# A change to a kernel

A Trainium2 kernel in raw Bass. Each change is traced through the code before it is run; then its result is given, and at the end why.

## The inputs

From the reference program:

~~~python
D_MODEL = 1024
BATCH = 1
SEQ = 2048
DEPTH = 1
DEC_BATCH = 8
DEC_SEQ = 16
PAST_LEN = 256
CHUNK = 64
LEFT_CHUNKS = 8
LEFT_CONTEXT = LEFT_CHUNKS * CHUNK
MIX_WIDTH = D_MODEL
HEAD_DIM = 64
ATT_WIDTH = MIX_WIDTH // 2
RWKV_WIDTH = MIX_WIDTH - ATT_WIDTH
ATT_HEADS = ATT_WIDTH // HEAD_DIM
RWKV_HEADS = RWKV_WIDTH // HEAD_DIM
MAX_REL_DIST = 128
DECAY_LORA = 64
ICLR_LORA = 64
RMS_EPS = 1e-6
GN_EPS = 64e-5
ATT_COLS = 4 * ATT_WIDTH
RWKV_SHIFT_COLS = 3 * RWKV_WIDTH + DECAY_LORA + ICLR_LORA
IN_COLS = ATT_COLS + RWKV_SHIFT_COLS + RWKV_WIDTH
kernel_name = 'hymba_chunkattn_rwkv7_stream_step'
F32 = jnp.float32
_drawn_inputs = setup_inputs
def setup_inputs(seed: int = 0) -> dict:
    key = jax.random.key(seed)
    ks = jax.random.split(key, 24)
    n = lambda i, shape: jax.random.normal(ks[i], shape, F32)
    win = min(LEFT_CONTEXT, PAST_LEN)
    return {
        'x_prompt': n(0, (BATCH, SEQ, D_MODEL)),
        'x_sample': n(1, (DEC_BATCH, DEC_SEQ, D_MODEL)),
        'cache_attn_k': n(2, (DEPTH, DEC_BATCH, ATT_HEADS, win, HEAD_DIM)),
        'cache_attn_v': n(3, (DEPTH, DEC_BATCH, ATT_HEADS, win, HEAD_DIM)),
        'state_rwkv_wkv': 0.1 * n(4, (DEPTH, DEC_BATCH, RWKV_HEADS, HEAD_DIM, HEAD_DIM)),
        'state_rwkv_shift': n(5, (DEPTH, DEC_BATCH, 1, RWKV_SHIFT_COLS)),
        'norm_gain': 1.0 + 0.05 * n(6, (DEPTH, D_MODEL)),
        'w_in': n(7, (DEPTH, D_MODEL, IN_COLS)) * D_MODEL ** -0.5,
        'q_norm_gain': 1.0 + 0.05 * n(8, (DEPTH, HEAD_DIM)),
        'k_norm_gain': 1.0 + 0.05 * n(9, (DEPTH, HEAD_DIM)),
        'rel_pos_bias': 0.1 * n(10, (DEPTH, ATT_HEADS, 2 * MAX_REL_DIST + 1)),
        'shift_mix': jax.random.uniform(ks[11], (DEPTH, RWKV_SHIFT_COLS), F32),
        'decay_base': jax.random.uniform(ks[12], (DEPTH, RWKV_WIDTH), F32, -6.0, -1.0),
        'decay_lora_up': 0.1 * n(13, (DEPTH, DECAY_LORA, RWKV_WIDTH)),
        'iclr_base': 0.1 * n(14, (DEPTH, RWKV_WIDTH)),
        'iclr_lora_up': n(15, (DEPTH, ICLR_LORA, RWKV_WIDTH)) * ICLR_LORA ** -0.5,
        'key_remove_scale': 0.85 + 0.05 * n(16, (DEPTH, RWKV_WIDTH)),
        'key_iclr_scale': 1.0 + 0.05 * n(17, (DEPTH, RWKV_WIDTH)),
        'bonus_scale': 0.1 * n(18, (DEPTH, RWKV_HEADS, HEAD_DIM)),
        'out_norm_gain': 1.0 + 0.05 * n(19, (DEPTH, RWKV_WIDTH)),
        'out_norm_bias': 0.01 * n(20, (DEPTH, RWKV_WIDTH)),
        'w_out': n(21, (DEPTH, MIX_WIDTH, D_MODEL)) * MIX_WIDTH ** -0.5,
    }
def setup_inputs(seed=0):
    import zlib
    import numpy as np
    out = dict(_drawn_inputs(seed))
    spreads = {}
    factors = {'q_norm_gain': 8.0, 'rel_pos_bias': 8.0, 'out_norm_gain': 3.085, 'out_norm_bias': 23.124}
    for name, (base, spread) in spreads.items():
        noise = np.random.default_rng([zlib.crc32(name.encode()), seed]).standard_normal(out[name].shape)
        drawn = base * np.exp(spread * noise) if base else spread * noise
        out[name] = __import__('jax').numpy.asarray(drawn.astype(out[name].dtype))
    for name, factor in factors.items():
        out[name] = (out[name] * factor).astype(out[name].dtype)
    return out
~~~

## The kernel

This version passes the check below. Parts that the changes do not touch are left out, as marked.

~~~python
import math
from contextlib import ExitStack
import concourse.bass as bass
from concourse import mybir
F32 = mybir.dt.float32
F32R = mybir.dt.float32r
ACT = mybir.ActivationFunctionType
ALU = mybir.AluOpType
AX_X = mybir.AxisListType.X
P = 128
D = 1024
KT = D // P
HD = 64
H = 8
# ... lines 15 to 38 left out
    return dram.rearrange("b s d -> (b s) d")
def clear_semaphores(nc, held):
    with nc.Block() as block:
        @block.gpsimd
        def _(pool):
            numbers = sorted(sem.num for sem in held)
            first = numbers[0]
            for now, after in zip(numbers, numbers[1:] + [None]):
                if after != now + 1:
                    pool.sem_clear(range(first, now + 1))
                    first = after
SHARED_W = 37376
AT_X, AT_W, AT_XT, AT_RAW, AT_TEMP = 0, 16384, 24576, 28672, 30720
AT_XS0, AT_CONSTS = AT_XT, AT_XT + SHIFT_COLS
AT_XS1, AT_PARAMS, AT_GATE_X = AT_W, AT_W + 2 * D, AT_W + 4 * D
AT_SPARE = AT_W + 4 * D - AW - P
SHIFT_W0, GT = 4, 4
SIZES = (4, 4, 3, 3, 3)
XS_BLOCKS, V_BLOCKS = (0, 1, 2, 3, 4, 5, 6, 7, 12), (8, 9, 10, 11)
XS_TILES = len(XS_BLOCKS)
def shift_units():
    units = []
    for g, n in enumerate(SIZES):
        blocks, values = [(g, c, None) for c in range(XS_TILES)], [(g, None, a) for a in range(n)]
        at = 5 if g == 0 else 0
        units += blocks[:at]
        for i in range(n):
            units += [blocks[at + i], values[i]]
        units += blocks[at + n:]
    return units
SHIFT_UNITS = shift_units()
def shift_stores(j, before):
    return sum(q % 2 == j for q, (g, c, a) in enumerate(SHIFT_UNITS[:before]) if c is not None)
class Shared:
    def __init__(self, nc, ctx):
        self.nc = nc
        self.base = (nc.sbuf_base + 31) // 32 * 32
        ctx.enter_context(nc.sbuf_tensor("slab", [P, SHARED_W], F32))
        def sem(name):
            return ctx.enter_context(nc.semaphore("n_" + name))
        self.shift_w_hi, self.shift_w_lo, self.shift_x_hi, self.shift_x_lo = (sem("shift_" + n) for n in ("w_hi", "w_lo", "x_hi", "x_lo"))
        self.shift_w_loaded, self.shift_x_loaded = [sem(f"shift_w_loaded{i}") for i in range(2)], sem("shift_x_loaded")
        self.xs_loaded, self.params_loaded = [sem(f"xs_loaded{i}") for i in range(2)], sem("params_loaded")
        self.consts_loaded = sem("consts_loaded")
        self.gate_w_loaded, self.gate_x_loaded = [[sem(f"{n}{i}") for i in range(2)] for n in ("gate_w_loaded", "gate_x_loaded")]
        self.gate_w_hi, self.gate_w_lo = sem("gate_w_hi"), sem("gate_w_lo")
        self.gate_x_hi, self.gate_x_lo = sem("gate_x_hi"), sem("gate_x_lo")
        self.out_w_loaded, self.out_w_hi, self.out_w_lo = [sem(f"out_w_loaded{i}") for i in range(4)], sem("out_w_hi"), sem("out_w_lo")
        self.g_loaded, self.o_loaded = [[sem(f"{n}{i}") for i in range(2)] for n in ("g_loaded", "o_loaded")]
        self.z_first_hi, self.z_first_lo = sem("z_first_hi"), sem("z_first_lo")
        self.silu_ready, self.z_ready = sem("silu_ready"), sem("z_ready")
        self.k_stored, self.v_stored, self.new_stored, self.att_stored = (sem(n + "_stored") for n in ("k", "v", "new", "att"))
        self.v_stored_by_token = sem("v_stored_by_token")
        self.xs_stored, self.shift_stored = [sem(f"xs_stored{i}") for i in range(2)], sem("shift_stored")
        self.o_stored, self.wkv_stored, self.y_stored = sem("o_stored"), sem("wkv_stored"), [sem(f"y_stored{i}") for i in range(2)]
        self.raw = [self.place(f"raw{i}", [P, KT, P], AT_RAW + i * D) for i in range(2)]
        self.shift_x = self.place("shift_x", [P, 4, KT, P], AT_XT)
        self.shift_w_first = [self.place("shift_w_" + n, [P, SHIFT_W0, KT, P], AT_W + i * SHIFT_W0 * D, F32R) for i, n in enumerate(("hi", "lo"))]
        self.shift_x_first = [self.place("shift_x_" + n, [P, KT, GT, P], AT_X + (2 * i + 1) * GT * D, F32R) for i, n in enumerate(("hi", "lo"))]
        self.xs = [self.place(f"xs{i}", [P, XS_TILES, P], w) for i, w in enumerate((AT_XS0, AT_XS1))]
        self.consts, self.params = self.place("consts", [P, CONST_W], AT_CONSTS), self.place("params", [P, PARAMS_W], AT_PARAMS)
        self.gate_w = [self.place("gate_w_" + n, [P, 2, KT, AW], AT_X + i * KT * D, F32R) for i, n in enumerate(("hi", "lo"))]
        self.gate_x = [self.place("gate_x_" + n, [P, KT, P], AT_GATE_X + i * D, F32R) for i, n in enumerate(("hi", "lo"))]
        self.out_w = [self.place("out_w_" + n, [P, KT, D], AT_X + i * KT * D, F32R) for i, n in enumerate(("hi", "lo"))]
        self.z_gate, self.z_att, self.z = ([self.place(f"{n}{i}", [P, 2, AW], AT_TEMP + (2 * m + i) * D) for i in range(2)]
                                           for m, n in enumerate(("z_gate", "z_att", "z")))
    def place(self, name, shape, word, dt=F32):
        assert word + math.prod(shape[1:]) <= SHARED_W
        return self.nc.alloc_sbuf_tensor_at(name, shape, dt, offset=self.base + 4 * word)
RING = SLOTS + 1
GAIN_AT, QK_GAIN_AT, FAR_AT, K_GAIN_AT, ATT_CONST_W = 0, KT, KT + 2, KT + 2 + H, KT + 2 + H + HD
def attention_phase(nc, io, shared):
    with ExitStack() as ctx:
        def sb(name, shape, dt=F32):
            return ctx.enter_context(nc.sbuf_tensor("a_" + name, shape, dt))
        held = []
        def sem(name):
            held.append(ctx.enter_context(nc.semaphore("a_" + name)))
            return held[-1]
        def bank(name, n=1):
# ... lines 119 to 124 stand in the diff
            return shared.place("a_" + name, shape, word, dt)
        w_hi, w_lo = (at(n, [P, KT, QKV], AT_X + i * KT * QKV, F32R) for i, n in enumerate(("w_hi", "w_lo")))
        x_tok = at("x", [P, D], AT_XT)
        xT = [at(f"xT{i}", [P, KT, P], word) for i, word in enumerate((AT_RAW, AT_RAW + D, AT_XT + D))]
        x_hi, x_lo = ([sb(f"x_{n}0", [P, KT, P], F32R), at(f"x_{n}1", [P, KT, P], AT_XT + (2 + i) * D, F32R)]
                      for i, n in enumerate(("hi", "lo")))
        stage = at("stage", [P, 3 * QKV], AT_TEMP)
        probs = [stage[:, i * PAIR_W:(i + 1) * PAIR_W].rearrange("p (e w) -> p e w", e=2) for i in range(2)]
        pT = stage[:, 2 * PAIR_W:3 * PAIR_W].rearrange("p (e j n) -> p e j n", e=2, j=SLOTS)
        ident = sb("ident", [P, P])
        consts = sb("consts", [P, ATT_CONST_W])
        gainT, k_gain = consts[:, GAIN_AT:GAIN_AT + KT], consts[:, K_GAIN_AT:K_GAIN_AT + HD]
        old_bias, new_bias = sb("old_bias", [P, H, OLD]), sb("new_bias", [P, H, P])
        qk, qk_sq_out = at("qk", [P, 2, AW], AT_TEMP + 3 * QKV), at("qk_sq", [P, AW], AT_TEMP + 3 * QKV + 2 * AW)
        k_out = sb("k_out", [P, AW])
        qT = [sb("qT0", [P, NP, P]), at("qT1", [P, NP, P], AT_TEMP + 3 * QKV + 3 * AW)]
        rstd, row = sb("rstd", [P, DEC + 1]), sb("row", [P, P])
        kT = sb("kT", [P, NP, RING, P])
        v = sb("v", [P, RING, AW])
        kT_words, v_words = kT[:].rearrange("p c r n -> p (c r n)"), v[:].rearrange("p r n -> p (r n)")
        w_raw = [words[:, i * QKV:(i + 1) * QKV] for words, n in ((stage, 3), (kT_words, 2), (v_words, 2)) for i in range(n)]
        RAWS = len(w_raw)
        oT, o_tok = sb("oT", [P, NP, P]), sb("o", [P, H, HD])
        small = sb("small", [P, 80])
        sumsq, logms, eps = (small[:, i:i + 1] for i in range(3))
        neg_max = [small[:, 4 + 2 * i:6 + 2 * i] for i in range(2)]
        row_sum = [small[:, 8 + 8 * i:16 + 8 * i] for i in range(2)]
        row_inv = small[:, 24:32]
        qk_ss, qk_rstd = small[:, 32:48], small[:, 48:64]
        ps_proj, ps_s, ps_p, ps_turn, ps_out = bank("proj"), bank("s", 3), bank("p", 2), bank("turn"), bank("out")
        ps_old = ps_s[:, 0:2 * OLD].rearrange("p (e n) -> p e n", e=2)
        ps_new = ps_s[:, 2 * OLD:2 * WIN].rearrange("p (e n) -> p e n", e=2)
        ps_newest = ps_s[:, 2 * WIN:2 * WIN + 2 * P].rearrange("p (e n) -> p e n", e=2)
        consts_loaded, bias_loaded, bias_less, bias_ready = sem("consts_loaded"), sem("bias_loaded"), sem("bias_less"), sem("bias_ready")
        ident_zero, ident_ready, eps_ready, mask_zero = sem("ident_zero"), sem("ident_ready"), sem("eps_ready"), sem("mask_zero")
        w_loaded = [sem(f"w_loaded{i}") for i in range(RAWS)]
        w_hi_ready, w_lo_ready = sem("w_hi_ready"), sem("w_lo_ready")
        x_loaded, xT_loaded = sem("x_loaded"), [sem(f"xT_loaded{i}") for i in range(3)]
        x_sumsq, x_logms, x_rstd = sem("x_sumsq"), sem("x_logms"), sem("x_rstd")
        rstd_stored, row_loaded, x_by_row, x_normed, xT_stored = sem("rstd_stored"), sem("row_loaded"), sem("x_by_row"), sem("x_normed"), sem("xT_stored")
        x_hi_ready, x_lo_ready = sem("x_hi_ready"), sem("x_lo_ready")
        proj_ready, proj_read = sem("proj_ready"), sem("proj_read")
        qk_sq, qk_summed, qk_logms = sem("qk_sq"), sem("qk_summed"), sem("qk_logms")
        qk_rstd_ready, qk_scaled, k_kept = sem("qk_rstd"), sem("qk_scaled"), sem("k_kept")
        qk_turned, qkT_ready = sem("qk_turned"), sem("qkT_ready")
        new_biased, old_biased = sem("new_biased"), sem("old_biased")
        new_scored, scored, max_ready = sem("new_scored"), sem("scored"), sem("max_ready")
        p_ready, p_turned, pT_ready, pv_done = sem("p_ready"), sem("p_turned"), sem("pT_ready"), sem("pv_done")
        oT_ready, o_turned = sem("oT_ready"), sem("o_turned")
        inv_ready, out_ready, out_stored = sem("inv_ready"), sem("out_ready"), shared.att_stored
        k_stored, v_stored, new_stored = shared.k_stored, shared.v_stored, shared.new_stored
        xp, xs = rows_of(io["x_prompt"], D), rows_of(io["x_sample"], D)
        ctx.callback(clear_semaphores, nc, held)
        block = ctx.enter_context(nc.Block())
        def x_rows(n):
            return xs if n == DEC else xp[n * P:(n + 1) * P, :]
        def first_slot(t):
            return max(SLOTS - 1 - t, 0)
        def ring(t, j):
            return (t - (SLOTS - 1) + j) % RING
        @block.sync
        def _(sp):
            def load_x(n):
                wait(sp, x_sumsq, n)
                sp.dma_start(x_tok[:], x_rows(n)).then_inc(x_loaded, 16)
            def load_xT(n):
                wait(sp, xT_stored, 16 * (n - 2))
                sp.dma_start(xT[n % 3][:], io["x_T"][n]).then_inc(xT_loaded[n % 3], 16)
            def store_rstd(n):
                sp.wait_ge(x_rstd, n + 1)
                sp.dma_start(io["rstd"][n].rearrange("(p o) -> p o", o=1), rstd[:, n:n + 1]).then_inc(rstd_stored, 16)
            def load_row(n):
                sp.wait_ge(rstd_stored, 16 * (n + 1))
                wait(sp, x_by_row, n)
                sp.dma_start(row[:], io["rstd"][n].rearrange("(o p) -> o p", o=1).broadcast_to([P, P])).then_inc(row_loaded, 16)
            def load_w(k):
                wait(sp, w_lo_ready, k - RAWS + 1)
                sp.dma_start(w_raw[k % RAWS], io["w_in"][0, k * P:(k + 1) * P, 0:QKV]).then_inc(w_loaded[k % RAWS], 16)
            def store_xT(n):
                sp.wait_ge(x_normed, n + 1)
# ... lines 205 to 233 left out
            sp.wait_ge(mask_zero, 1)
            sp.dma_start(old_bias[:, :, FAR:OLD], io["near_bias"][:, :, 0:P]).then_inc(bias_loaded, 16)
# ... lines 236 to 270 left out
        def _(pool):
            nc.gpsimd.memset(ident[:], 0.0).then_inc(ident_zero, 1)
            pool.wait_ge(ident_zero, 1)
            nc.gpsimd.affine_select(out=ident[:], in_=ident[:], compare_op=ALU.not_equal, fill=1.0, base=0,
                                    pattern=[[-1, P]], channel_multiplier=1).then_inc(ident_ready, 1)
            nc.gpsimd.memset(old_bias[:], 0.0).then_inc(mask_zero, 1)
# ... lines 277 to 280 left out
            def norm_x(n):
                pool.wait_ge(row_loaded, 16 * (n + 1))
                pool.wait_ge(x_lo_ready, n + 1)
                by_token = row[:].rearrange("p (o n) -> p o n", o=1).broadcast_to([P, KT, P])
                nc.gpsimd.tensor_tensor(xT[n % 3][:], xT[n % 3][:], by_token, ALU.mult).then_inc(x_by_row, 1)
                pool.wait_ge(x_by_row, n + 1)
                gain = gainT.rearrange("p (k o) -> p k o", o=1).broadcast_to([P, KT, P])
                nc.gpsimd.tensor_tensor(xT[n % 3][:], xT[n % 3][:], gain, ALU.mult).then_inc(x_normed, 1)
            def keep_k(n):
                pool.wait_ge(qk_scaled, 2 * n + 2)
                wait(pool, k_stored, 16 * (n - 12))
                gain = k_gain.rearrange("p (o d) -> p o d", o=1).broadcast_to([P, H, HD])
                nc.gpsimd.tensor_tensor(k_out[:].rearrange("p (h d) -> p h d", h=H),
                                        qk[:, 1, :].rearrange("p (h d) -> p h d", h=H), gain, ALU.mult).then_inc(k_kept, 1)
            pool.wait_ge(mask_zero, 1)
# ... lines 296 to 298 left out
            far = consts[:, FAR_AT:FAR_AT + H].rearrange("p (h o) -> p h o", o=1).broadcast_to([P, H, P])
# ... lines 300 to 305 left out
            nc.gpsimd.tensor_tensor(old_bias[:, :, FAR:OLD], old_bias[:, :, FAR:OLD], far, ALU.subtract).then_inc(bias_less, 1)
            pool.wait_ge(bias_less, 2)
            nc.gpsimd.memset(old_bias[CH:P, :, 0:CH], MASKED).then_inc(bias_ready, 1)
# ... lines 309 to 321 left out
        def _(act):
# ... lines 323 to 364 left out
            def read_qT(n):
                act.wait_ge(qk_turned, 2 * n + 1)
                wait(act, scored, NP * (n - 1))
                nc.scalar.activation(qT[n % 2][:], ps_turn[:].rearrange("p (c n) -> p c n", c=NP), ACT.Copy,
                                     scale=consts[:, QK_GAIN_AT:QK_GAIN_AT + 1]).then_inc(qkT_ready, 1)
            def read_kT(n):
                act.wait_ge(qk_turned, 2 * n + 2)
                wait(act, scored, NP * (n - 1))
                nc.scalar.activation(kT[:, :, n % RING, :], ps_turn[:].rearrange("p (c n) -> p c n", c=NP), ACT.Copy,
# ... lines 374 to 457 left out
        def _(dve):
# ... lines 459 to 471 left out
            def scale_qk(n, g):
                dve.wait_ge(qk_rstd_ready, 2 * n + g + 1)
                r = qk_rstd[:, g * H:(g + 1) * H].rearrange("p (h o) -> p h o", o=1).broadcast_to([P, H, HD])
                x = qk[:, g, :].rearrange("p (h d) -> p h d", h=H)
                nc.vector.tensor_tensor(x, x, r, ALU.mult).then_inc(qk_scaled, 1)
            def bias_and_max(t, c):
# ... lines 478 to 483 left out
                if lo * P < OLD:
                    nc.vector.scalar_tensor_tensor(out=out[:, :, lo * P:OLD], in0=ps_old[:, :, lo * P:OLD], scalar=SCALE,
                                                   in1=old_bias[:, 2 * c:2 * c + 2, lo * P:OLD], op0=ALU.mult,
# ... lines 487 to 494 left out
            def normalise(t):
# ... lines 496 to 498 left out
                inv = row_inv.rearrange("p (h o) -> p h o", o=1).broadcast_to([P, H, HD])
                nc.vector.tensor_tensor(o_tok[:], ps_turn[:].rearrange("p (h d) -> p h d", h=H), inv,
# ... lines 501 to 543 left out
        def _(pe):
# ... lines 545 to 553 left out
                    pe.wait_ge(w_lo_ready, k + 1)
                    for g in range(3):
                        mm = nc.tensor.matmul(ps_s[:, g * 512:(g + 1) * 512], x_hi[0][:, k, :], w_lo[:, k, g * AW:(g + 1) * AW],
                                              start=False, stop=k == KT - 1)
                        if k == KT - 1:
                            mm.then_inc(proj_ready, 1)
            def projection(n):
                for g in range(3):
                    for k in range(KT):
                        for i, (a, w) in enumerate(((x_hi, w_hi), (x_hi, w_lo), (x_lo, w_hi))):
                            if k == 0 and i == 0:
                                if g == 0:
                                    pe.wait_ge(x_hi_ready, n + 1)
                                    pe.wait_ge(x_lo_ready, n + 1)
                                if n > 1 or g > 0:
                                    pe.wait_ge(proj_read, 3 * n + g)
                            mm = nc.tensor.matmul(ps_proj[:], a[n % 2][:, k, :], w[:, k, g * AW:(g + 1) * AW],
                                                  start=(k == 0 and i == 0), stop=(k == KT - 1 and i == 2))
                            if k == KT - 1 and i == 2:
                                mm.then_inc(proj_ready, 1)
                            yield
            def turn_qk(n, g):
                pe.wait_ge(qk_scaled, 2 * n + g + 1)
                wait(pe, qkT_ready, 2 * n + g)
                if g == 0:
                    wait(pe, out_ready, n - 2)
                for c in range(NP):
                    last = nc.tensor.transpose(ps_turn[:, c * P:(c + 1) * P], qk[:, g, c * P:(c + 1) * P], ident[:])
                last.then_inc(qk_turned, 1)
            def scores(t, c):
                s, lo = NP * t + c, first_slot(t)
                if c == 0:
                    pe.wait_ge(qkT_ready, 2 * t + 2)
                    if t == 0:
                        pe.wait_ge(proj_read, 3)
                wait(pe, new_biased, s)
                wait(pe, old_biased, s - NP)
                wait(pe, pT_ready, s - 1)
                def product(e, a, b, out):
                    half, r = slice(e * HD, (e + 1) * HD), ring(t, a)
                    return nc.tensor.matmul(out, qT[t % 2][half, c, :], kT[half, c, r:r + b - a, :].rearrange("p j n -> p (j n)"),
                                            start=True, stop=True)
                product(0, SLOTS - 1, SLOTS, ps_new[:, 0, :]).then_inc(new_scored, 1)
                cut = next((j for j in range(lo + 1, SLOTS - 1) if ring(t, j) == 0), SLOTS - 1)
                for a, b in ((lo, cut), (cut, SLOTS - 1)):
                    for e in (1, 0):
                        if a < b:
                            product(e, a, b, ps_old[:, e, a * P:b * P])
                pe.wait_ge(new_scored, s + 1)
                product(1, SLOTS - 1, SLOTS, ps_new[:, 1, :]).then_inc(scored, 1)
            def turn_probs(t, c):
                s, lo = NP * t + c, first_slot(t)
                pe.wait_ge(p_ready, 2 * s + 2)
                wait(pe, pT_ready, s)
                for e in range(2):
                    for j in range(lo, SLOTS):
                        if j < SLOTS - 1:
                            nc.tensor.transpose(ps_p[:, e * 512 + j * P:e * 512 + (j + 1) * P], probs[s % 2][:, e, j * P:(j + 1) * P], ident[:])
                pe.wait_ge(new_biased, min(s + 2, NP * TILES))
                for e in range(2):
                    last = nc.tensor.transpose(ps_newest[:, e, :], probs[s % 2][:, e, OLD:WIN], ident[:])
                last.then_inc(p_turned, 1)
            def weigh_values(t, c):
                lo = first_slot(t)
                pe.wait_ge(pT_ready, NP * t + c + 1)
                if c == 0:
                    pe.wait_ge(proj_read, 3 * (t + 1))
                    wait(pe, oT_ready, t)
                for j in range(lo, SLOTS):
                    for e in range(2):
                        h = 2 * c + e
                        mm = nc.tensor.matmul(ps_out[e * HD:(e + 1) * HD, c * P:(c + 1) * P],
                                              v[:, ring(t, j), h * HD:(h + 1) * HD], pT[:, e, j, :],
                                              start=(j == lo), stop=(j == SLOTS - 1))
                mm.then_inc(pv_done, 1)
            def turn_o(t):
                pe.wait_ge(oT_ready, t + 1)
                pe.wait_ge(qkT_ready, min(2 * (t + 2), 2 * DEC) + 2)
                wait(pe, out_ready, t if t == TILES - 1 else 0)
                for c in range(NP):
# ... lines 634 to 639 stand in the diff
                for _ in range(n):
                    next(ahead, None)
            fill(3 * KT)
            turn_qk(0, 0)
            turn_qk(0, 1)
            for t in range(TILES):
                if t > 0:
                    ahead = projection(t + 1)
                scores(t, 0)
                if t > 0:
                    weigh_values(t - 1, 2)
                if t > 1:
                    turn_o(t - 2)
                if t > 0:
                    turn_probs(t - 1, 3)
                fill(24 if t > 0 else 12)
                scores(t, 1)
                if t > 0:
                    weigh_values(t - 1, 3)
                turn_probs(t, 0)
                fill(24 if t > 0 else 12)
                scores(t, 2)
                weigh_values(t, 0)
                turn_qk(t + 1, 0)
                turn_probs(t, 1)
                fill(12)
                scores(t, 3)
                weigh_values(t, 1)
                turn_qk(t + 1, 1)
                turn_probs(t, 2)
                fill(12)
            weigh_values(TILES - 1, 2)
            turn_o(TILES - 2)
            turn_probs(TILES - 1, 3)
            weigh_values(TILES - 1, 3)
            turn_o(TILES - 1)
WIDTHS = (4, 8, 16, 32, 64)
def shape_constants():
    import numpy as np
    p = np.arange(P)[:, None]
    c = np.arange(P)[None, :]
    s = p % HD
    t = np.arange(HD)[None, :]
    out = {"ident": p == c, "head_ones": p // HD == c // HD, "head_of": p // HD == np.arange(2)[None, :],
           "stream_of": s // SL == np.arange(NS // 2)[None, :],
           "stream_cols": np.broadcast_to((np.arange(NS // 2)[:, None] == t // SL).reshape(1, -1), (P, NS // 2 * HD)),
           "eye": s == t, "pairs": (s // 2 == t // 2) & (s <= t)}
    for mode, size in (("p", CH), ("s", SL)):
        same = s // size == t // size
        out[f"gram_{mode}"] = np.concatenate([same & (s < t), same & (s <= t)], 1)
        out[f"run_{mode}"] = np.broadcast_to(np.arange(PAIRS * P)[None, :] % size != 0, (P, PAIRS * P))
    out["levels"] = np.concatenate([(s // w == t // w) & (s % w >= w // 2) & (t % w < w // 2) | (s == t)
                                    for w in WIDTHS], 1)
    return {k: np.ascontiguousarray(v, np.float32) for k, v in out.items()}
PARAMS = [(name, PAIRS) for name in ("decay_base", "iclr_base", "key_remove_scale", "key_iclr_scale", "bonus_scale")]
PARAMS += [("lora", AW), ("out_norm", 2 * AW // 2)]
PARAM_AT, PARAMS_W = {}, 0
for _name, _n in PARAMS:
    PARAM_AT[_name] = (PARAMS_W, _n)
    PARAMS_W += _n
CONST_AT, CONST_W = {}, 0
for _name, _v in shape_constants().items():
    CONST_AT[_name] = (CONST_W, _v.shape[1])
    CONST_W += _v.shape[1]
SHIFT_TILES = SHIFT_COLS // P
def rwkv_projection_phase(nc, io, shared):
    with ExitStack() as ctx:
        def sb(name, shape, dt=F32):
            return ctx.enter_context(nc.sbuf_tensor("j_" + name, shape, dt))
        held = []
        def sem(name):
            held.append(ctx.enter_context(nc.semaphore("j_" + name)))
            return held[-1]
        def at(name, shape, word, dt=F32):
            return shared.place("j_" + name, shape, word, dt)
        W_PARTS = ((0, SHIFT_W0, AT_W), (4, 7, AT_TEMP), (7, SHIFT_TILES, None))
        def weights(n, i):
            parts, tensors = [], []
            for a, b, word in W_PARTS:
                size, name = (b - a) * D, f"w_{n}{a}_"
# ... lines 720 to 780 left out
        def _(sp):
# ... lines 782 to 823 left out
            sp.dma_start(v_share[:], io["shift_v"][0:1, :].broadcast_to([P, AW])).then_inc(mix_loaded, 16)
# ... lines 825 to 867 left out
        def _(pool):
# ... lines 869 to 886 left out
        def _(act):
# ... lines 888 to 964 left out
        def _(dve):
# ... lines 966 to 1008 left out
        def _(pe):
# ... lines 1010 to 1035 left out
    while any(a is not None for a in at):
        i = min((a, i) for i, a in enumerate(at) if a is not None)[1]
        at[i] = next(runs[i], None)
def rwkv_phase(nc, io, shared):
    with ExitStack() as ctx:
# ... lines 1041 to 1107 left out
        ps_level, ps_s = ctx.enter_context(nc.psum_tensor("r_ps_level", [P, NCH * 512], F32)), bank("s")
        ps_rhs, ps_y, ps_gate = bank("rhs"), bank("y"), bank("gate")
        def const(name, mode=None):
            at, n = CONST_AT[name if mode is None else f"{name}_{mode}"]
            return consts[:, at:at + n]
        ident = const("ident")
# ... lines 1114 to 1131 left out
        def spread(ap, n):
            return ap.rearrange("p (k o) -> p k o", o=1).broadcast_to([P, ap.shape[1], n])
        def repeated(ap, n):
            return ap.rearrange("p (o w) -> p o w", o=1).broadcast_to([P, n, ap.shape[1]])
# ... lines 1136 to 1159 left out
        job_written, job_read = ({n: sem(f"{n}_{what}") for n in JOBS} for what in ("written", "read"))
# ... lines 1161 to 1272 left out
        def _(sp):
# ... lines 1274 to 1406 left out
        def _(pool):
# ... lines 1408 to 1450 left out
            def back(t, u, mode):
                if mode == "s":
                    streams = const("stream_of").rearrange("p (o b q) -> p o b q", o=1, q=1).broadcast_to([P, PAIRS, NB, HD])
                    def of_streams(x, n):
                        return x[:, units_of(n), :].rearrange("p m (o d) -> p m o d", o=1).broadcast_to([P, PAIRS, NB, HD])
                    for n in range(NCH):
# ... lines 1457 to 1461 left out
                        if n == 1:
# ... lines 1463 to 1467 left out
                            base = gn[:, 1].rearrange("p (o c) d -> p o (c d)", o=1).broadcast_to([P, NCH, PAIRS * HD])
# ... lines 1469 to 1472 left out
            def tail(t, u, mode):
# ... lines 1474 to 1486 left out
                gain, base = (gn[:, j].rearrange("p (o c) d -> p o (c d)", o=1).broadcast_to(both) for j in range(2))
# ... lines 1488 to 1520 left out
        def _(act):
# ... lines 1522 to 1714 left out
        def _(dve):
# ... lines 1716 to 1799 left out
            def decay_state(t, u, n):
                dve.wait_ge(s_added, 2 * t + n + 1)
                nc.vector.tensor_tensor(state[:], state[:], g_last[u][:, :, n:n + 1].broadcast_to([P, PAIRS, HD]),
                                        ALU.mult).then_inc(state_ready, 1)
            def back(t, u, mode):
# ... lines 1805 to 1828 left out
                else:
# ... lines 1830 to 1832 left out
                    stream_cols = const("stream_cols").rearrange("p (o b l) -> p o b l", o=1, b=NB).broadcast_to([P, 2, NB, CH])
                    for n in range(NCH):
# ... lines 1835 to 1837 left out
                        for c in range(PAIRS):
                            src = ar[u][:, c, n].rearrange("p k (o l) -> p k o l", o=1).broadcast_to([P, 2, NB, CH])
                            nc.vector.tensor_tensor(ar_of[:, c], src, stream_cols, ALU.mult).then_inc(ar_masked, 1)
                if mode == "s":
                    need(dve, t, "g_last")
                    dve.wait_ge(states_loaded, 16)
                    for n in range(NCH):
# ... lines 1845 to 1852 left out
                        g_l = g_last[u][:, :, now].rearrange("p c (b o) -> p c b o", o=1).broadcast_to([P, PAIRS, NB, HD])
                        nc.vector.tensor_tensor(states[:, :, now, :], states[:, :, now, :], g_l, ALU.mult).then_inc(dec_state, 1)
            def tail(t, u, mode):
# ... lines 1856 to 1864 left out
                if mode == "s":
# ... lines 1866 to 1868 left out
                    gain = gn[:, 0].rearrange("p (o c) d -> p o (c d)", o=1).broadcast_to([P, NCH, PAIRS * HD])
# ... lines 1870 to 1944 left out
        def _(pe):
            all_units = [(n, c) for n in range(NCH) for c in range(PAIRS)]
            def turn_two(t, name, src, name_swap, src_swap):
                ps, done = free_bank(t, name)
                ps_swap, done_swap = free_bank(t, name_swap)
                for n, c in all_units:
                    for g in range(2):
                        last = nc.tensor.matmul(ps[half(g), cols(n, c)], src[half(g), c, chunk(n)], ident[half(g), half(g)],
                                                start=True, stop=True)
                    for g in range(2):
                        last_swap = nc.tensor.matmul(ps_swap[half(1 - g), cols(n, c)], src_swap[half(g), c, chunk(n)], ident[half(g), half(g)],
# ... lines 1956 to 2175 left out
            def out(t, u, mode):
                def turn(n, i):
# ... lines 2178 to 2182 left out
                    for k in range(4):
                        last = nc.tensor.transpose(ps_job[i][:, k * P:(k + 1) * P],
                                                   z_gate[n][:].rearrange("p g d -> p (g d)")[:, (4 * i + k) * P:(4 * i + k + 1) * P], ident)
# ... lines 2186 to 2203 left out
                def turn_next(i):
# ... lines 2205 to 2209 left out
                    for k in range(4):
                        last = nc.tensor.transpose(ps_job[1][:, k * P:(k + 1) * P],
                                                   z[0][:].rearrange("p g d -> p (g d)")[:, (4 * i + k) * P:(4 * i + k + 1) * P], ident)
# ... lines 2213 to 2224 left out
def output_phase(nc, io, shared):
    with ExitStack() as ctx:
# ... lines 2227 to 2241 left out
        ident = sb("ident", [P, P])
# ... lines 2243 to 2254 left out
        ps_s = ctx.enter_context(nc.psum_tensor("o_ps_s", [P, 512], F32))
# ... lines 2256 to 2275 left out
        def _(sp):
# ... lines 2277 to 2341 left out
        def _(pool):
            nc.gpsimd.memset(ident[:], 0.0).then_inc(ident_zero, 1)
            pool.wait_ge(ident_zero, 1)
            nc.gpsimd.affine_select(out=ident[:], in_=ident[:], compare_op=ALU.not_equal, fill=1.0, base=0,
# ... lines 2346 to 2349 left out
        def _(act):
# ... lines 2351 to 2375 left out
        def _(dve):
# ... lines 2377 to 2440 left out
        def _(pe):
            def turn(n):
                pe.wait_ge(z_ready, n + 1)
                wait(pe, z_lo_ready, n - 1)
                for k in range(KT):
                    last = nc.tensor.transpose(ps_zT[:, k * P:(k + 1) * P], z[n % 2][:].rearrange("p g d -> p (g d)")[:, k * P:(k + 1) * P],
                                               ident[:])
# ... lines 2448 to 2467 left out
            def turn_probs(b):
                pe.wait_ge(p_ready, b + 1)
                for s in range(DK + 1):
                    last = nc.tensor.transpose(ps_s[:, s * P:(s + 1) * P], probs[:, s * P:(s + 1) * P], ident[:])
# ... lines 2472 to 2519 left out
def laid_out(inputs):
# ... lines 2521 to 2549 left out
    rows += [np.broadcast_to(table[:, 2 * MAXREL], (P, H)), np.broadcast_to(inputs["k_norm_gain"][0], (P, HD))]
# ... lines 2551 to 2588 left out
~~~

## The check

Each version is built for the chip and then run in the instruction-level simulator with its race detector on. The run must end, and the outputs must be finite and agree with the reference within bounds. A version can fail by a data race, a semaphore race, a deadlock, NaN or inf, wrong values, a read of memory that it has not written, or a refusal by the build. The simulator fills memory that was never written with NaN and refuses most reads of bytes that still belong to an earlier tile.

## Change 1, to the kernel above

~~~diff
--- before.py
+++ after.py
@@ -119,6 +119,7 @@
             return ctx.enter_context(nc.psum_tensor("a_ps_" + name, [P, n * 512], F32))
         QKV = 3 * AW
         NP = 4
+        WARM_UP = 5
         OLD = WIN - P
         PAIR_W = 2 * WIN
         def at(name, shape, word, dt=F32):
@@ -634,6 +635,9 @@
                     last = nc.tensor.transpose(ps_turn[:, c * P:(c + 1) * P], oT[:, c, :], ident[:])
                 last.then_inc(o_turned, 1)
             pe.wait_ge(ident_ready, 1)
+            for _ in range(WARM_UP):
+                nc.tensor.matmul(ps_turn[:], ident[:], ident[:].rearrange("p (o n) -> p o n", o=1).broadcast_to([P, 4, P]),
+                                 start=True, stop=True)
             first_projection()
             ahead = projection(1)
             def fill(n):
~~~

### Trace

1. The diff, hunk by hunk.
 - Hunk 1 adds the Python constant `WARM_UP = 5` in `attention_phase`. It touches no buffer.
 - Hunk 2 adds five TensorE matmuls after `pe.wait_ge(ident_ready, 1)` and before `first_projection()`. Stationary is `ident[:]`, [128,128] fp32. Moving is `ident` viewed as [128,4,128] with a step of 0 in the middle. Output is `ps_turn[:]`, [128,512] fp32, `start=True, stop=True`. No semaphore is incremented or waited on.

2. Name order: `WARM_UP` is defined beside `NP = 4` in the enclosing function, before the PE block's closure runs. It is read only there. `ps_turn` comes from `bank("turn")` with n=1, so it is [128, 512] fp32: 2048 bytes per partition, exactly one bank. No memory is added.

3. Is `ident` written before the first read? Pool does `memset(ident[:], 0.0).then_inc(ident_zero, 1)`, waits on it, then `affine_select(...).then_inc(ident_ready, 1)`. The increment sits on the last writer, and PE waits for 1 ahead of the loop. All 128×128 words are written. `ident` is an `sb(...)` tensor of its own, not placed on the shared slab, and no printed line writes it again. Both operands are finite and complete.

4. Are the operands legal? Contraction is over 128 partitions, M = 128, N = 4·128 = 512, which is the moving limit and one bank of fp32. Both inputs are fp32, as in `product`, which multiplies `qT` and `kT`, both fp32 by the defaults of `sb` and `at`. The partition dimension of the moving view is dim 0 at one row; the later dims are [0,4] and [1,128], which stay within the row. A repeated source is a read only, so nothing is written twice. `rearrange("p (o n) -> p o n", o=1)` gives [128,1,128], and `broadcast_to([P, 4, P])` expands only the size-1 dim, the same form as `by_token` uses on `row`.

5. Could the shapes disagree? The output is 2-D [128,512] and the moving view is 3-D [128,4,128]. Both have 512 free elements per partition. The view cannot be flattened because the step of 0 does not merge with the inner run. `product` flattens its moving view, so the printed code gives no example of a mixed rank. The Trainium skill does not say whether a builder compares ranks; the instruction itself takes separate patterns. This stays a small open risk of a refusal.

6. Do the five writes collide with each other? Trips 0, 1, ..., 4 all write the whole `ps_turn` bank from one full 128-row tile. The Trainium skill's page "PSUM — Partial Sum Buffer" says matmuls start and complete in program order; its collision between TensorE writes concerns different row tiles. All five use rows 0-127, so that case does not arise.

7. The next PE neighbours are `first_projection()`, whose printed matmuls write `ps_s`, and `fill(3 * KT)`, 24 calls of `projection(1)`. With 3·8·3 = 72 matmuls in that generator, the first 24 are g = 0 and write `ps_proj`. Both are other banks. `x_hi` and `w_hi` are untouched by the warm-up.

8. Who else touches `ps_turn` early? The first printed PE use is `turn_qk(0, 0)`: it waits for `qk_scaled` ≥ 1, then transposes four 128-column blocks that cover all 512 columns. These follow the warm-up on the same engine in order. ScalarE's `read_qT(0)` starts with `act.wait_ge(qk_turned, 1)`, incremented by the last transpose, so the five warm-up writes are complete before any read. `normalise` reads the bank for output rows only after scoring and value weighing; its wait lines are left out, but `turn_o` issues its transposes much later. `read_kT(0)` waits for `qk_turned` ≥ 2.

9. Do stale bits or data leak? Each warm-up matmul leaves an identity repeated four times, with `has_written` set. Could the transposes add onto it? After `turn_qk(0, 0)` the same condition already holds for `turn_qk(0, 1)`: written data and bits from earlier transposes. For fp32 transposes that overwrite there, the first one overwrites too. A middle trip (t = 7) and the last reuse the bank many times over, so the initial content has no lasting role.

10. Do semaphore counts shift? No `then_inc` is attached, so `proj_ready`, `qk_turned` and `o_turned` keep their values. The added PE wait chain is empty, so no cycle can form; work is only later by five matmuls. `ident_ready` was already awaited at this point.

11. Weighing: the riskiest new access is the unsignalled write of `ps_turn`, closed by PE program order together with `last.then_inc(qk_turned, 1)` and `act.wait_ge(qk_turned, 2 * n + 1)`. The remaining doubt is a builder check on the 2-D output against the 3-D moving view. The forecast is a pass with unchanged outputs.

Verdict before the run: it passes the check (chance of passing: 90 in 100).

### Result

The version passed the check.

## Why change 1 passed

A near version failed with a data race:

~~~text
RaceCondition: Single-core race (core 0)
WRITE(a_old_bias) without proper synchronization with prior op READ(a_old_bias) which is PE instruction #5, but this WRITE is only synchronized with PE instructions through #0. The current op is SDMA packets on HWDGE queue of SP (qSPDynamicHW) engines 0,1,2,3,4,5,6,7,8,9,10,11,12,13,14,15 (#13 on engine 0).
Prior Instruction I-2598 :  PE Matmult out=[dt.float32@a_ps_turn_set:[[512, 128], [1, 512]]] in=[dt.float32@a_old_bias_set:[[4096, 128], [1, 512]], dt.float32@a_ident_set:[[128, 128], [1, 128]]] start_tensor_calc=True stop_tensor_calc=True tile_size=(128, 128) tile_position=(0, 0) 
[cut]
~~~

From that version to this one:

~~~diff
--- before.py
+++ after.py
@@ -636,7 +636,7 @@
                 last.then_inc(o_turned, 1)
             pe.wait_ge(ident_ready, 1)
-            pe.wait_ge(mask_zero, 1)
             for _ in range(WARM_UP):
-                nc.tensor.matmul(ps_turn[:], ident[:], old_bias[:, 0, 0:512], start=True, stop=True)
+                nc.tensor.matmul(ps_turn[:], ident[:], ident[:].rearrange("p (o n) -> p o n", o=1).broadcast_to([P, 4, P]),
+                                 start=True, stop=True)
             first_projection()
             ahead = projection(1)
~~~

The change could most easily have broken at the moving operand: a warm-up matmul needs a tensor already written and not rewritten while TensorE may still read it. `ident` meets this. Pool's `memset` and `affine_select` finish before `.then_inc(ident_ready, 1)`, PE waits with `pe.wait_ge(ident_ready, 1)`, and no printed attention line writes `ident` afterwards.

The near version read `old_bias[:, 0, 0:512]` behind `pe.wait_ge(mask_zero, 1)`. That wait orders the read after Pool's zero fill, but nothing holds back the next writer. The wait printed directly before SP's own write is on `mask_zero` too, and SP then issues `sp.dma_start(old_bias[:, :, FAR:OLD], io["near_bias"][:, :, 0:P])`. The message names READ(a_old_bias) by PE instruction #5 against a write from the SP queue. That DMA is likely the writer, since the message does not print its source line.

The rule comes from the message: a write must be synchronized with prior reads, not only reads with prior writes. On the output side, `ps_turn` is rewritten by PE's own `turn_qk` transposes, and `read_qT` waits for `qk_turned` from the last one.

The trace in hindsight. The forecast was right. Step 3 decided it: it found the completed writer, PE's wait, and no later printed write of `ident`. Steps 6 and 8 close the output side through TensorE program order and `act.wait_ge(qk_turned, 2 * n + 1)`. The result settles step 5's doubt: the build accepts a 2-D output with a 3-D moving view with a step of 0. It also settles, for the simulator, that the fp32 transposes overwrite the warm-up data; step 9 rested that on an "If" and on the passing kernel's reuse of the bank, and the run says nothing on it for the chip. Step 8 rested partly on `normalise` wait lines that are left out, and step 7 on the unprinted part of `first_projection`.

To carry over. When adding dummy matmuls that borrow an existing tensor, check both its last writer before the read and its next writer after it; a wait for the first does not hold back the second.
